# Interleave kernel: loads and stores split over the Sync and Scalar queues, last trip woven into idle input tiles, semaphore cleanup rearranged

A Trainium2 kernel in Tile, reviewed for correctness before it was run.

## The reference

~~~python
import numpy as np
def setup_inputs():
    batch, seq, dim = 32, 256, 1024
    return {
        "x": np.random.randn(batch, seq, dim).astype(np.float32),
        "y": np.random.randn(batch, seq, dim).astype(np.float32),
    }
def reference(x: np.ndarray, y: np.ndarray) -> np.ndarray:
    batch, seq, dim = x.shape
    result = np.zeros((batch, seq, dim * 2), dtype=np.float32)
    result[..., 0::2] = x
    result[..., 1::2] = y
    return result.astype(np.float32)
import numpy as _np_drawn
_drawn = setup_inputs
def setup_inputs():
    _np_drawn.random.seed(255864058)
    return _drawn()
~~~

## The kernel before

This version passed the check below.

~~~python
import concourse.bass as bass
import concourse.tile as tile
from concourse import mybir
def _interleave(nc, x, y, out):
    P = 128
    W = 8192
    H = W // 2
    total = 1
    for s in x.shape:
        total *= s
    n = total // (P * W)
    assert n * P * W == total
    def rows(ap, names, k):
        flat = ap.rearrange("b s d -> (b s d)")
        return flat[k * names : (k + 1) * names].rearrange("(p w) -> p w", p=P)
    fp32 = mybir.dt.float32
    xt = [nc.alloc_sbuf_tensor(f"xt{b}", [P, W], fp32).ap() for b in (0, 1)]
    yt = [nc.alloc_sbuf_tensor(f"yt{b}", [P, W], fp32).ap() for b in (0, 1)]
    ot = [nc.alloc_sbuf_tensor(f"ot{b}", [P, W], fp32).ap() for b in (0, 1)]
    xsem = [nc.alloc_semaphore(f"xsem{b}") for b in (0, 1)]
    hsem = nc.alloc_semaphore("hsem")
    tsem = nc.alloc_semaphore("tsem")
    ysem = [nc.alloc_semaphore(f"ysem{b}") for b in (0, 1)]
    woven = nc.alloc_semaphore("woven")
    osem = [nc.alloc_semaphore(f"osem{b}") for b in (0, 1)]
    xs = [rows(x, P * W, k) for k in range(n)]
    ys = [rows(y, P * W, k) for k in range(n)]
    os_ = [rows(out, 2 * P * W, k) for k in range(n)]
    nc.sync.dma_start(out=xt[0][:, :H], in_=xs[0][:, :H]).then_inc(xsem[0], 16)
    few = (slice(0, P, P // 16), slice(0, 128))
    nc.scalar.dma_start(out=os_[0][few], in_=xs[0][few]).then_inc(tsem, 16)
    nc.scalar.dma_start(out=xt[0][:, H:], in_=xs[0][:, H:]).then_inc(hsem, 16)
    for k in range(n):
        b = k % 2
        if k >= 2:
            nc.sync.wait_ge(woven, 4 * (k - 2) + 3)
        if k:
            nc.sync.dma_start(out=xt[b], in_=xs[k]).then_inc(xsem[b], 16)
        if k >= 2:
            nc.sync.wait_ge(woven, 4 * (k - 2) + 4)
        nc.sync.dma_start(out=yt[b], in_=ys[k]).then_inc(ysem[b], 16)
    for k in range(n):
        b = k % 2
        for h in (0, 1):
            c = slice(h * H, (h + 1) * H)
            if h == 0:
                nc.vector.wait_ge(xsem[b], 16 * (k // 2 + 1))
            elif k == 0:
                nc.vector.wait_ge(hsem, 16)
            if k:
                nc.vector.wait_ge(osem[h], 16 * k)
            nc.vector.tensor_copy(out=ot[h][:, 0::2], in_=xt[b][:, c]).then_inc(woven, 1)
            if h == 0:
                nc.vector.wait_ge(ysem[b], 16 * (k // 2 + 1))
            nc.vector.tensor_copy(out=ot[h][:, 1::2], in_=yt[b][:, c]).then_inc(woven, 1)
    nc.scalar.wait_ge(tsem, 16)
    for k in range(n):
        for h in (0, 1):
            nc.scalar.wait_ge(woven, 4 * k + 2 * h + 2)
            nc.scalar.dma_start(
                out=os_[k][:, h * W : (h + 1) * W], in_=ot[h]
            ).then_inc(osem[h], 16)
    nc.scalar.wait_ge(osem[0], 16 * n)
    used = sorted(s.num for s in [*xsem, hsem, tsem, *ysem, woven, osem[0]])
    assert used == list(range(used[0], used[-1] + 1)), used
    nc.scalar.sem_clear(range(used[0], used[-1] + 1))
    nc.sync.nop(nofuse=True).wait_op(osem[1], 16 * n, "sem-ge").then_inc(
        osem[1], -16 * n
    )
def kernel_body(tc, x, y, out):
    nc = tc.nc
    tc.close()
    tc.compile()
    _interleave(nc, x, y, out)
    blocks = nc.main_func.blocks
    for engine in (mybir.EngineType.SP, mybir.EngineType.Activation):
        opening = blocks[0].instructions
        at, moved = next(
            (b, i)
            for b in blocks[1:]
            for i in b.instructions
            if i.engine == engine and i.opcode == "DMACopy"
        )
        assert not (moved.sync_info and moved.sync_info.on_wait)
        body = at.instructions
        body.remove(moved)
        gate = next(
            n
            for n, i in enumerate(opening)
            if i.engine == engine and i.opcode == "Drain"
        )
        opening.insert(gate, moved)
        at.instructions = body
        blocks[0].instructions = opening
_INS = ['x', 'y']
_OUTS = [((32, 256, 2048), 'float32')]
def kernel(**inputs):
    import numpy as _np
    import concourse.bacc as _bacc
    import concourse.tile as _tile
    from concourse import mybir as _mybir
    from concourse.bass_utils import run_bass_kernel_spmd as _run
    nc = _bacc.Bacc("TRN2", target_bir_lowering=False, num_devices=1)
    arrays, args = {}, []
    for name in _INS:
        a = _np.ascontiguousarray(inputs[name])
        if a.dtype.kind in "iu":
            a = a.astype(_np.int64)
        arrays[f"in_{name}_dram"] = a
        args.append(nc.dram_tensor(f"in_{name}_dram", a.shape, _mybir.dt.from_np(a.dtype), kind="ExternalInput").ap())
    for i, (shape, dtype) in enumerate(_OUTS):
        dt = _mybir.dt.from_np(_np.dtype(dtype))
        args.append(nc.dram_tensor(f"out_{i}_dram", shape, dt, kind="ExternalOutput").ap())
    with _tile.TileContext(nc) as tc:
        kernel_body(tc, *args)
    r = _run(nc, [arrays], core_ids=[0])
    got = tuple(r.results[0][f"out_{i}_dram"] for i in range(len(_OUTS)))
    return got[0]
~~~

## The change

The kernel interleaves `x` and `y` along the last axis in eight double-buffered chunks. The change lets the Sync queue carry the x refills and the first output half, and the Scalar queue the y refills and the second half, with chunk 0 loaded in halves on both queues and chunk 1 prefetched whole. The last chunk is woven into the input tiles that have become free, so Vector need not wait for the previous stores to drain. At the end Scalar clears one contiguous range of semaphores after its own stores, and Sync takes `osem[0]` back to zero.

~~~diff
--- before.py
+++ after.py
@@ -16,57 +16,64 @@
     fp32 = mybir.dt.float32
     xt = [nc.alloc_sbuf_tensor(f"xt{b}", [P, W], fp32).ap() for b in (0, 1)]
     yt = [nc.alloc_sbuf_tensor(f"yt{b}", [P, W], fp32).ap() for b in (0, 1)]
     ot = [nc.alloc_sbuf_tensor(f"ot{b}", [P, W], fp32).ap() for b in (0, 1)]
+    osem = [nc.alloc_semaphore(f"osem{b}") for b in (0, 1)]
     xsem = [nc.alloc_semaphore(f"xsem{b}") for b in (0, 1)]
     hsem = nc.alloc_semaphore("hsem")
-    tsem = nc.alloc_semaphore("tsem")
+    gsem = nc.alloc_semaphore("gsem")
     ysem = [nc.alloc_semaphore(f"ysem{b}") for b in (0, 1)]
     woven = nc.alloc_semaphore("woven")
-    osem = [nc.alloc_semaphore(f"osem{b}") for b in (0, 1)]
     xs = [rows(x, P * W, k) for k in range(n)]
     ys = [rows(y, P * W, k) for k in range(n)]
     os_ = [rows(out, 2 * P * W, k) for k in range(n)]
-    nc.sync.dma_start(out=xt[0][:, :H], in_=xs[0][:, :H]).then_inc(xsem[0], 16)
-    few = (slice(0, P, P // 16), slice(0, 128))
-    nc.scalar.dma_start(out=os_[0][few], in_=xs[0][few]).then_inc(tsem, 16)
-    nc.scalar.dma_start(out=xt[0][:, H:], in_=xs[0][:, H:]).then_inc(hsem, 16)
+    def woven_in(k, h):
+        if k == n - 1:
+            return (xt if h == 0 else yt)[(k + 1) % 2]
+        return ot[h]
+    lo, hi = slice(0, H), slice(H, W)
+    nc.sync.dma_start(out=xt[0][:, lo], in_=xs[0][:, lo]).then_inc(xsem[0], 16)
+    nc.scalar.dma_start(out=xt[0][:, hi], in_=xs[0][:, hi]).then_inc(hsem, 16)
+    nc.sync.dma_start(out=yt[0][:, lo], in_=ys[0][:, lo]).then_inc(ysem[0], 16)
+    nc.scalar.dma_start(out=yt[0][:, hi], in_=ys[0][:, hi]).then_inc(gsem, 16)
+    nc.sync.dma_start(out=xt[1], in_=xs[1]).then_inc(xsem[1], 16)
+    nc.scalar.dma_start(out=yt[1], in_=ys[1]).then_inc(ysem[1], 16)
     for k in range(n):
         b = k % 2
-        if k >= 2:
-            nc.sync.wait_ge(woven, 4 * (k - 2) + 3)
-        if k:
-            nc.sync.dma_start(out=xt[b], in_=xs[k]).then_inc(xsem[b], 16)
-        if k >= 2:
-            nc.sync.wait_ge(woven, 4 * (k - 2) + 4)
-        nc.sync.dma_start(out=yt[b], in_=ys[k]).then_inc(ysem[b], 16)
+        for h, (eng, t, src, sem) in enumerate(
+            ((nc.sync, xt, xs, xsem), (nc.scalar, yt, ys, ysem))
+        ):
+            eng.wait_ge(woven, 4 * k + 2 * h + 2)
+            eng.dma_start(
+                out=os_[k][:, h * W : (h + 1) * W], in_=woven_in(k, h)
+            ).then_inc(osem[h], 16)
+            if k + 2 < n:
+                if h == 0:
+                    eng.wait_ge(woven, 4 * k + 3)
+                eng.dma_start(out=t[b], in_=src[k + 2]).then_inc(sem[b], 16)
     for k in range(n):
         b = k % 2
         for h in (0, 1):
             c = slice(h * H, (h + 1) * H)
             if h == 0:
                 nc.vector.wait_ge(xsem[b], 16 * (k // 2 + 1))
             elif k == 0:
                 nc.vector.wait_ge(hsem, 16)
-            if k:
+            if 0 < k < n - 1:
                 nc.vector.wait_ge(osem[h], 16 * k)
-            nc.vector.tensor_copy(out=ot[h][:, 0::2], in_=xt[b][:, c]).then_inc(woven, 1)
+            dst = woven_in(k, h)
+            nc.vector.tensor_copy(out=dst[:, 0::2], in_=xt[b][:, c]).then_inc(woven, 1)
             if h == 0:
                 nc.vector.wait_ge(ysem[b], 16 * (k // 2 + 1))
-            nc.vector.tensor_copy(out=ot[h][:, 1::2], in_=yt[b][:, c]).then_inc(woven, 1)
-    nc.scalar.wait_ge(tsem, 16)
-    for k in range(n):
-        for h in (0, 1):
-            nc.scalar.wait_ge(woven, 4 * k + 2 * h + 2)
-            nc.scalar.dma_start(
-                out=os_[k][:, h * W : (h + 1) * W], in_=ot[h]
-            ).then_inc(osem[h], 16)
-    nc.scalar.wait_ge(osem[0], 16 * n)
-    used = sorted(s.num for s in [*xsem, hsem, tsem, *ysem, woven, osem[0]])
+            elif k == 0:
+                nc.vector.wait_ge(gsem, 16)
+            nc.vector.tensor_copy(out=dst[:, 1::2], in_=yt[b][:, c]).then_inc(woven, 1)
+    nc.scalar.wait_ge(osem[1], 16 * n)
+    used = sorted(s.num for s in [*xsem, hsem, gsem, *ysem, woven, osem[1]])
     assert used == list(range(used[0], used[-1] + 1)), used
     nc.scalar.sem_clear(range(used[0], used[-1] + 1))
-    nc.sync.nop(nofuse=True).wait_op(osem[1], 16 * n, "sem-ge").then_inc(
-        osem[1], -16 * n
+    nc.sync.nop(nofuse=True).wait_op(osem[0], 16 * n, "sem-ge").then_inc(
+        osem[0], -16 * n
     )
 def kernel_body(tc, x, y, out):
     nc = tc.nc
     tc.close()
~~~

## The check

The check is the build for the chip, then a run in the instruction-level simulator with its race detector on. The run must end, and the outputs must be finite and agree with the reference within bounds. The ways it can end:

A. it passes
B. a data race: two accesses to the same memory (SBUF, PSUM or DRAM) that nothing orders, a PSUM bank conflict among them
C. a semaphore race: a wait that different increments can meet, or an increment or clear that is not ordered with a wait and can change what the wait sees
D. deadlock or hang: instructions wait on each other for ever, whether the build finds the cycle, the simulator stops, or the run times out
E. NaN or inf turns up in an output or on the way
F. wrong values: finite, but they differ from the reference by more than the check allows
G. a read of memory that was never written or still holds another tile's data, or an access out of bounds
H. the build refuses the kernel: no space, an operand or instruction that the hardware rules do not allow, or a check of the builder such as low-precision accumulation
I. the chip stops the program with an error

## The review, before the run

**Sizes.** `total` is 8,388,608 and `P * W` is 1,048,576, so n = 8. Six tiles of 32 KiB per partition make 192 KiB, as before. Output half h takes input columns `c`, so indices and dtype are right.

**Vector counts.** Trip k raises `woven` to 4k+1 (x, half 0), 4k+2 (y, half 0), 4k+3 (x, half 1) and 4k+4 (y, half 1), ending at 32.

**Refills.** `xt[b]` is last read by copy 4k+3, and Sync waits `4 * k + 3` before refilling it. `yt[b]` is last read by copy 4k+4, and Scalar has already waited for 4k+4. Safe.

**Load semaphores.** `xsem` and `ysem` each reach 64 in four steps of 16. Each refill is issued only after the Vector wait on the previous step, so no two increments of one of them are in flight together. `ysem[0]` is raised first from Sync and later from Scalar, but these are ordered too. `hsem` and `gsem` each have one increment of 16 and one wait. Safe.

**Output tiles.** For k = 1..6 Vector waits `osem[h]` at 16k before overwriting `ot[h]`. Stores 6 and 7 may be in flight together on one `osem`, but the only later wait is 128, the full total. Safe.

**Last trip.** k = 7 reads `xt[1]`, `yt[1]` and writes `xt[0]`, `yt[0]`. Loads 6 into those tiles were waited for at 64, and no store ever read them before. The remaining hazard is write-after-read on Vector alone: copy 27 reads `xt[0]` and copy 29 writes it; copy 28 reads `yt[0]` and copy 31 writes it. No semaphore separates them, but the queue is in order and other copies lie between. Probably accepted, though the old code had no such pair.

**Deadlock.** Chunks 0 and 1 load without waits, and every later wait depends on an earlier trip or on Vector's copies of the same trip. None found.

**Build.** The allocation order makes `osem[1]` through `woven` contiguous, so the assert holds. The first DMA on each engine has no wait, so the move into the opening block is legal.

**Cleanup, the least trusted place.** Scalar runs `nc.scalar.wait_ge(osem[1], 16 * n)` and then `sem_clear` over a range that includes `woven`. Sync is also a waiter on `woven`: `eng.wait_ge(woven, 4 * k + 2 * h + 2)` waits for 26 at k = 6 and 30 at k = 7.

What proves to Scalar that Sync has passed these waits? Scalar's chain runs through `osem[1]` = 128, its own store, `woven` ≥ 32 and Vector's copies. Vector's last evidence from Sync is `xsem[1]` ≥ 64, from the load of `xs[7]` issued after `woven` ≥ 23, and `osem[0]` ≥ 96, from store 5.

At k = 7 the condition `if 0 < k < n - 1` skips the `osem` wait, so store 6 on Sync is never observed by Vector. Sync's last two waits are followed only by stores that raise `osem[0]`, and Scalar never waits on `osem[0]`.

So the waits for 26 and 30 are unordered with the clear. If Sync lagged, `woven` would drop to 0 beneath its wait and Sync would hang. Real timing makes that unlikely, since a whole store must complete first, but no semaphore orders it.

The old code was covered: Sync's last `woven` wait was 24, followed by the `ys[7]` load, which Vector waited for before Scalar's final stores. Moving stores to Sync removed that chain. Having Scalar wait for `osem[0]` at 128 as well before clearing would restore it, provided Sync's lowering of `osem[0]` is ordered after that wait.

The other cleared semaphores are waited on only by Vector or Scalar, before the clear. `osem[0]` is lowered by Sync after its own total. Safe.

Chances: A 28%, B 11%, C 53%, D 3%, E 0.5%, F 1%, G 1%, H 2%, I 0.5%.

Forecast: C

## The result

The version failed with a data race.

~~~text
RaceCondition: Single-core race (core 0)
WRITE(xt0) without proper synchronization with prior op READ(xt0) which is DVE instruction #25, but this WRITE is only synchronized with DVE instructions through #24.
Prior Instruction I-189 : DVE TensorCopy wait:S[osem0]>=96 out=[dt.float32@ot0_set:[[8192, 128], [2, 4096]]] in=[dt.float32@xt0_set:[[8192, 128], [1, 4096]]]  update:S[woven]++1
Current Instruction I-196 : DVE TensorCopy wait:S[xsem1]>=64 out=[dt.float32@xt0_set:[[8192, 128], [2, 4096]]] in=[dt.float32@xt1_set:[[8192, 128], [1, 4096]]]  update:S[woven]++1
~~~

## The repair

A later version passed the same check. Against the failing version:

~~~diff
--- before.py
+++ after.py
@@ -17,7 +17,7 @@
     xt = [nc.alloc_sbuf_tensor(f"xt{b}", [P, W], fp32).ap() for b in (0, 1)]
     yt = [nc.alloc_sbuf_tensor(f"yt{b}", [P, W], fp32).ap() for b in (0, 1)]
     ot = [nc.alloc_sbuf_tensor(f"ot{b}", [P, W], fp32).ap() for b in (0, 1)]
-    osem = [nc.alloc_semaphore(f"osem{b}") for b in (0, 1)]
+    osem = [nc.alloc_semaphore(f"osem{b}") for b in (1, 0)][::-1]
     xsem = [nc.alloc_semaphore(f"xsem{b}") for b in (0, 1)]
     hsem = nc.alloc_semaphore("hsem")
     gsem = nc.alloc_semaphore("gsem")
@@ -60,6 +60,8 @@
                 nc.vector.wait_ge(hsem, 16)
             if 0 < k < n - 1:
                 nc.vector.wait_ge(osem[h], 16 * k)
+            if k == n - 1 and h == 0:
+                nc.vector.wait_ge(woven, 4 * k)
             dst = woven_in(k, h)
             nc.vector.tensor_copy(out=dst[:, 0::2], in_=xt[b][:, c]).then_inc(woven, 1)
             if h == 0:
@@ -67,12 +69,12 @@
             elif k == 0:
                 nc.vector.wait_ge(gsem, 16)
             nc.vector.tensor_copy(out=dst[:, 1::2], in_=yt[b][:, c]).then_inc(woven, 1)
-    nc.scalar.wait_ge(osem[1], 16 * n)
-    used = sorted(s.num for s in [*xsem, hsem, gsem, *ysem, woven, osem[1]])
+    nc.scalar.wait_ge(osem[0], 16 * n)
+    used = sorted(s.num for s in [*xsem, hsem, gsem, *ysem, woven, osem[0]])
     assert used == list(range(used[0], used[-1] + 1)), used
     nc.scalar.sem_clear(range(used[0], used[-1] + 1))
-    nc.sync.nop(nofuse=True).wait_op(osem[0], 16 * n, "sem-ge").then_inc(
-        osem[0], -16 * n
+    nc.sync.nop(nofuse=True).wait_op(osem[1], 16 * n, "sem-ge").then_inc(
+        osem[1], -16 * n
     )
 def kernel_body(tc, x, y, out):
     nc = tc.nc
~~~

## Which parts matter

Each of these was run through the same check:

- only the part of the repair at lines 20 to 20 (from `osem = [nc.alloc_semaphore(f"osem{b}") for b in (0, 1)]`) of the failing version: was refused by the build ("AssertionError: [100, 102, 103, 104, 105, 106, 107, 108] /   line 122, in kernel: kernel_body(tc, *args) /   line 81, in kernel_body: _interleave(nc, x, y, out)")
- only the part of the repair at lines 63 to 63 (from `dst = woven_in(k, h)`) of the failing version: failed with a semaphore race ("SemaphoreRace: Activation (I-203) clears semaphore 108:woven from 32 to 0 and is not ordered after SP (I-132)'s wait for it >= 26, which this update can make false again: on hardware the wait may pass before that, after it, or never.")
- only the part of the repair at lines 70 to 75 (from `nc.scalar.wait_ge(osem[1], 16 * n)`) of the failing version: was refused by the build ("AssertionError: [100, 102, 103, 104, 105, 106, 107, 108] /   line 122, in kernel: kernel_body(tc, *args) /   line 81, in kernel_body: _interleave(nc, x, y, out)")
- the repair without its part at lines 20 to 20 (from `osem = [nc.alloc_semaphore(f"osem{b}") for b in (0, 1)]`) of the failing version: was refused by the build ("AssertionError: [100, 102, 103, 104, 105, 106, 107, 108] /   line 124, in kernel: kernel_body(tc, *args) /   line 83, in kernel_body: _interleave(nc, x, y, out)")
- the repair without its part at lines 63 to 63 (from `dst = woven_in(k, h)`) of the failing version: failed with a data race, as before
- the repair without its part at lines 70 to 75 (from `nc.scalar.wait_ge(osem[1], 16 * n)`) of the failing version: was refused by the build ("AssertionError: [100, 102, 103, 104, 105, 106, 107, 108] /   line 124, in kernel: kernel_body(tc, *args) /   line 83, in kernel_body: _interleave(nc, x, y, out)")

## Why

**The fault.** `woven_in` sends the last trip's output into input tiles: `return (xt if h == 0 else yt)[(k + 1) % 2]`. With n = 8 and k = 7, half 0 goes to `xt[0]` and half 1 to `yt[0]`. Vector itself read those tiles in trip 6. The guard `if 0 < k < n - 1:` drops the `osem` wait on trip 7, and nothing replaces it.

**The two instructions.** The prior op waits for `osem0` at 96. That is `16 * k` for k = 6, h = 0, so it is copy 4·6+1 = 25, which matches "DVE instruction #25". It reads the first half of `xt0`. The current op waits for `xsem1` at 64. That is `16 * (k // 2 + 1)` for k = 7, h = 0, copy 29, and it writes the even columns of all of `xt0`.

**Why "through #24".** Going by the message, the detector credits Vector only with its own copies whose completion came back to it through a wait.

- Copy 25, `osem[0]` at 96: the k = 5 store on Sync, issued after `woven` 4·5+2 = 22.
- Copy 26, `ysem[0]` at 64: the `ys[6]` load, issued in trip 4 after `woven` 20.
- Copy 27, `osem[1]` at 96: the k = 5 store on Scalar, issued after `woven` 4·5+2+2 = 24.
- Copy 29, `xsem[1]` at 64: the `xs[7]` load, issued in trip 5 after `woven` 23.

The highest is 24, so reads by copies 25 to 28 are unordered with copy 29. Copy 27 also reads `xt0`. Copies 26 and 28 read `yt0`, which copy 31 writes under the same lack of a wait. The tool names only the first pair.

The old kernel had no such pair: its copies read only input tiles and wrote only `ot`.

**What removes it.** The added lines `if k == n - 1 and h == 0:` and `nc.vector.wait_ge(woven, 4 * k)` make Vector wait for its own count of 28 before copy 29. That orders every trip 6 read before every trip 7 write, in both tiles. It is a real ordering, and it cannot deadlock, because copies 1 to 28 precede it. The runs agree: without this part the data race returns "as before", and with it alone the data race is no longer reported.

**A second fault behind it.** With that part alone, the check reports a semaphore race. Scalar's clear of `woven` is not ordered after Sync's wait for 26. Before the clear Scalar's last wait is for `osem[1]`, which its own stores raise, while Sync's last stores raise `osem[0]`.

The other two parts cure this. Scalar now waits for `osem[0]` at 128, whose last step follows Sync's wait for `woven` 30. Sync takes down `osem[1]` instead. The reversed allocation puts `osem[0]` next to `xsem` so that the cleared range is contiguous. Each of the two without the other trips the kernel's assert with `[100, 102, 103, 104, 105, 106, 107, 108]`. Neither has any bearing on the data race.

**Not settled.** Whether the tool would report the `yt0` pairs on their own, and whether narrower waits (27 before copy 29, 28 before copy 31) would pass, was not run.

## On a chip

Nothing shown proves harm on a chip for this data race. The Trainium skill's "VectorE: DVE Perf Modes" page measures stale data for same-engine read-after-write with no wait, and says one intervening op removes it. Here the hazard is write-after-read, and by the code at least one 4096-element copy lies between each reader and the writer, so the detector may be objecting to an order that the engine would keep.

## The review in hindsight

The review found the failing hazard and then waved it through: "No semaphore separates them, but the queue is in order and other copies lie between. Probably accepted, though the old code had no such pair." It took it as likely that the detector treats Vector's queue order as synchronisation. No line of the passing version supported that, since no copy there overwrote what another copy had read.

Listing Vector's waits before copy 29 and the `woven` count behind each would have given 24, short of copy 27, the last reader of `xt[0]`. The review rightly named copy 27, the last reader of `xt[0]`; the tool reported copy 25, an earlier reader that no wait covers either.

Its chosen letter was C. The semaphore race it worked out was real: the run with only the Vector wait added reports exactly Scalar's clear of `woven` against Sync's wait for 26, and the repair makes Scalar wait for `osem[0]`, which the review suggested, though in place of `osem[1]` and not in addition to it. But the copy that races comes in trip 7 on Vector, and the clear comes after all of Scalar's stores, so the data race was met first.

## What to carry to other kernels

When a change lets an engine write into a buffer that the same engine read earlier, do not count its program order as synchronisation for this check. List the engine's waits, find the highest own count that each one proves, and compare it with the last reader; here a wait on the engine's own counter, up to at least that reader, removed the reported race.

When stores or loads move to another queue, also trace again which waits the final semaphore clear is ordered after. One reported race can hide another that only appears once the first is repaired.
